# A change to a kernel

A Trainium2 kernel in Tile for eight cores. Each change is traced through the code before it is run; then its result is given, and at the end why.

## The inputs

From the reference program:

~~~python
D_MODEL = 1024
BATCH = 1
SEQ = 2048
DEPTH = 1
MIX_WIDTH = D_MODEL
ATT_WIDTH = MIX_WIDTH // 2
RWKV_WIDTH = MIX_WIDTH - ATT_WIDTH
HD_ATT = 64
H_ATT = ATT_WIDTH // HD_ATT
HD_RWKV = 64
H_RWKV = RWKV_WIDTH // HD_RWKV
Q_LORA = 256
KV_LATENT = 128
IDX_HEADS = 8
IDX_DIM = 64
TOPK_MAX = 256
Q_BLOCK = 128
NUM_BUCKETS = 32
MAX_DISTANCE = 128
DECAY_LORA = 64
AAA_LORA = 64
GATE_LORA = 160
GN_EPS = 64e-5
ATT_COLS = Q_LORA + KV_LATENT + IDX_DIM + IDX_HEADS
RWKV_COLS = 3 * RWKV_WIDTH + DECAY_LORA + AAA_LORA + GATE_LORA
IN_COLS = ATT_COLS + RWKV_COLS
D_FF = -(-8 * D_MODEL // 768) * 256
NORM_EPS = 1e-6
kernel_name = "hybrid_dsa_rwkv7_sandwich_adaln"
~~~

The reference program's inputs, by name, type and shape, before any split over the cores:

~~~text
x: bfloat16 [1, 2048, 1024]
c: bfloat16 [1, 1024]
rel_bias: bfloat16 [32, 8]
ada_w: bfloat16 [1, 1024, 6144]
ada_b: bfloat16 [1, 6144]
mix_pre_norm: bfloat16 [1, 1024]
mix_post_norm: bfloat16 [1, 1024]
ffn_pre_norm: bfloat16 [1, 1024]
ffn_post_norm: bfloat16 [1, 1024]
w_in: bfloat16 [1, 1024, 2280]
q_norm: bfloat16 [1, 256]
w_uq: bfloat16 [1, 256, 8, 64]
w_idx_q: bfloat16 [1, 256, 8, 64]
kv_norm: bfloat16 [1, 128]
idx_k_norm: bfloat16 [1, 64]
w_uk: bfloat16 [1, 8, 128, 64]
w_uv: bfloat16 [1, 8, 128, 64]
mu_shift: bfloat16 [1, 1824]
w0: bfloat16 [1, 512]
w_decay_up: bfloat16 [1, 64, 512]
a0: bfloat16 [1, 512]
w_aaa_up: bfloat16 [1, 64, 512]
w_gate_up: bfloat16 [1, 160, 512]
k_k: bfloat16 [1, 512]
k_a: bfloat16 [1, 512]
r_k: bfloat16 [1, 8, 64]
ln_x_gain: bfloat16 [1, 512]
ln_x_bias: bfloat16 [1, 512]
w_out: bfloat16 [1, 1024, 1024]
w_ffn_gate: bfloat16 [1, 1024, 2816]
w_ffn_up: bfloat16 [1, 1024, 2816]
w_ffn_down: bfloat16 [1, 2816, 1024]
~~~

## The kernel

This version passes the check below. Parts that the changes do not touch are left out, as marked.

~~~python
import contextlib
import ml_dtypes
import numpy as np
import concourse.bass as bass
import concourse.tile as tile
from concourse import mybir
from concourse.kernels.custom_comms.mesh import tile_mesh_allgather_device, tile_mesh_alltoall_device
F32 = mybir.dt.float32
BF = mybir.dt.bfloat16
FH = mybir.dt.float16
FR = mybir.dt.float32r
AF = mybir.ActivationFunctionType
OP = mybir.AluOpType
AX = mybir.AxisListType
GROUPS = [list(range(8))]
ALL8 = ("core_a", "core_b", "hbm")
NBIS = 13
DFF = 2816
NFT = DFF // 128
def input_shard_spec():
    return {"ada_w": (None, None, ALL8), "ada_b": (None, ALL8)}
def _t5_bucket(rel):
    nf = np.maximum(rel, 1).astype(np.float32)
    large = 16 + (np.log(nf / np.float32(16)) / np.float32(np.log(8.0)) * np.float32(16)).astype(np.int32)
    return np.where(rel < 16, rel, np.minimum(large, 31))
def _consts():
    p = np.arange(128)
    hh, ii = p // 16, p % 16
    cols = {}
    cols["ident"] = np.eye(128)
    dup = np.zeros((128, 128))
    dup[p % 64, p] = 1
    cols["dup"] = dup
    cols["blk1"] = blk = (p[:, None] // 64 == p[None] // 64).astype(np.float64)
    cols["mlow"] = blk * (p[:, None] > p[None])
    cols["mup"] = blk * (p[:, None] < p[None])
    cols["mupi"] = blk * (p[:, None] <= p[None])
    D = np.zeros((128, 8, 128))
    for j in range(8):
        D[p, j, 16 * j + ii] = 1
    cols["D"] = D.reshape(128, 1024)
    cols["R"] = D.transpose(2, 1, 0).reshape(128, 1024)
    E = np.zeros((128, 16))
    E[p, p % 16] = 1
    cols["E"] = E
    F = np.zeros((128, 8))
    F[p, p // 16] = 1
    cols["F"] = F
    hs = np.zeros((128, 2))
    hs[p, p // 64] = 1
    cols["hsel"] = hs
    sel = np.zeros((128, 2, 64))
    for par in range(2):
        sel[64 * par + np.arange(64), par, np.arange(64)] = 1
    cols["sel"] = sel.reshape(128, 128)
    cols["ones"] = np.ones((128, 128))
    off, n = {}, 0
    for k, v in cols.items():
        off[k] = (n, v.shape[1])
        n += v.shape[1]
    arr = np.concatenate(list(cols.values()), 1).astype(np.float32)
    return arr, off
class Arena:
    def __init__(self, pool, base, size):
        self.pool, self.cur, self.end, self.tags = pool, base, base + size, {}
    def __call__(self, shape, dt, name, tag=None, bufs=1, size=0):
        tag = tag or name
        if tag not in self.tags:
            n = mybir.dt.size(dt)
            for d in shape[1:]:
                n *= d
            n = max(size, (n + 31) // 32 * 32)
            self.tags[tag] = self.cur, bufs
            self.cur += n * bufs
            assert self.cur <= self.end, (name, self.cur, self.end)
        off, bufs = self.tags[tag]
        return self.pool.tile(shape, dt, name=name, tag=tag, bufs=bufs, offset=off)
def kernel(tc, ins, outs):
    with contextlib.ExitStack() as es:
        _kernel(tc, ins, outs, es)
def _kernel(tc, ins, outs, es):
    nc = tc.nc
    pid = nc.partition_id()
    V, S, G, PE = nc.vector, nc.scalar, nc.gpsimd, nc.tensor
    dma = nc.sync.dma_start
    def mm(out, lhsT, rhs, start, stop):
        PE.matmul(out, lhsT, rhs, start=start, stop=stop, skip_group_check=True)
    carr, coff = _consts()
    cdram = nc.inline_tensor(carr.astype(ml_dtypes.bfloat16), name="kconst_b")
    c32 = np.zeros((128, 54), np.float32)
    c32[:, :16] = np.arange(16)
    c32[:, 16:48] = 2.0 ** -np.arange(32)
    c32[:, 48:54] = [256.0, 1536.5, 1.0, -1.0, 0.0, 1.0]
    cdram32 = nc.inline_tensor(c32, name="kconst_f")
    rtab = np.zeros((8, 128, 2), np.float32)
    for r in range(8):
        rtab[r, :, 0] = r
        rtab[r, :, 1] = float(r > 0)
    rdram = nc.inline_tensor(rtab, name="kconst_r")
    v = np.arange(383)
    rel = 255 - v
    oh = np.zeros((32, 383), np.float32)
    oh[_t5_bucket(np.maximum(rel, 0)), v] = 1
    oh[31, :] -= 1
    ohdram = nc.inline_tensor(oh.astype(ml_dtypes.bfloat16), name="kconst_oh")
    big = es.enter_context(tc.sbuf_pool(name="big", bufs=1))
    pp = es.enter_context(tc.psum_pool(name="pp", bufs=1))
    KB = 1024
    cp = Arena(big, 0 * KB, 44 * KB)
    attw = Arena(big, 44 * KB, 28 * KB)
    qsE = Arena(big, 72 * KB, 12 * KB)
    qs = Arena(big, 84 * KB, 56 * KB)
    qsB = Arena(big, 178 * KB, 28 * KB)
    rkA = Arena(big, 72 * KB, 8 * KB)
    rkB = Arena(big, 80 * KB, 28 * KB)
    rkP = Arena(big, 80 * KB, 8 * KB)
    rkC = Arena(big, 92 * KB, 16 * KB)
    scA = Arena(big, 108 * KB, 32 * KB)
    early = Arena(big, 140 * KB, 38 * KB)
    ew = Arena(big, 178 * KB, 12 * KB)
    ixS = Arena(big, 116 * KB, 8 * KB)
    ixr = Arena(big, 124 * KB, 4 * KB)
    ck = Arena(big, 194 * KB, 12 * KB)
    cr = Arena(big, 140 * KB, 28 * KB)
    cs = Arena(big, 168 * KB, 30 * KB)
    wk2 = Arena(big, 128 * KB, 12 * KB)
    fwA = Arena(big, 140 * KB, 25 * KB)
    fwX = Arena(big, 108 * KB, 16 * KB)
    fwW = Arena(big, 165 * KB, 40 * KB)
    fwD = Arena(big, 72 * KB, 55 * KB)
    fwO = Arena(big, 165 * KB, 32 * KB)
    PSB = {"ps": (0, 4), "wide": (0, 2), "acc": (8192, 1), "tp": (10240, 1), "r": (12288, 2), "acc2": (12288, 1), "tp2": (14336, 1)}
    def ps(tag="ps", dt=F32):
        off, bufs = PSB[tag]
        n = (512 if dt == F32 else 1024) * (2 if tag == "wide" else 1)
        return pp.tile([128, n], dt, name="ps_" + tag, tag=tag, bufs=bufs, offset=off)
    pos = {}
    def load_rows(part, dst, names, q):
        n = 0
        for name in names:
            src = ins[name]
            if len(src.shape) == 3:
                src = src.rearrange("o h d -> o (h d)")
            ln = src.shape[1]
            full, rem = ln // 128, ln % 128
            if full:
                q.dma_start(out=dst[n:n + full, :], in_=src[:, 0:full * 128].rearrange("o (a p) -> (o a) p", p=128))
            if rem:
                q.dma_start(out=dst[n + full:n + full + 1, 0:rem], in_=src[:, full * 128:ln])
            pos[name] = (part, n)
            n += full + (1 if rem else 0)
        return n
    tabw = cp([1, 8], F32, "tabw")
    V.memset(tabw[:], 0.0)
    S.activation(tabw[:, 0:1], tabw[:, 1:2], AF.Exp)
    crow = cp([14, 128], BF, "crow")
    load_rows(0, crow, ["c", "ada_b"], nc.scalar)
    kb = cp([128, carr.shape[1]], BF, "kb")
    nc.scalar.dma_start(out=kb[:, 0:256], in_=cdram[:, 0:256])
    ada = qs([128, 8, 768], BF, "ada")
    adv = ins["ada_w"][0].rearrange("(k p) c -> p k c", p=128)
    for kt in range(0, 8, 2):
        dma(out=ada[:, kt:kt + 2, :], in_=adv[:, kt:kt + 2, :])
    vrow = [cp([128, 128], BF, f"vrow{i}") for i in range(2)]
    for i in range(2):
        G.memset(vrow[i][:], 0.0)
    load_rows(0, vrow[0], ["mix_pre_norm", "idx_k_norm", "kv_norm", "q_norm"], nc.sync)
    xc = qs([128, 2, 1024], BF, "xc")
    xi = cp([128, 2, 1024], BF, "xi")
    xcv = ins["x"].rearrange("o (r t p) d -> p (o r) t d", r=8, t=2)
    xiv = ins["x"].rearrange("o (t q r) d -> q t (o r) d", t=2, r=8)
    for t in range(2):
        dma(out=xc[:, t, :], in_=xcv[:, bass.ds(pid, 1), t, :].rearrange("q o d -> q (o d)"))
    watt = qs([128, 8, 464], BF, "watt")
    win = ins["w_in"][0].rearrange("(k p) c -> p k c", p=128)
    for kt in range(0, 8, 4):
        dma(out=watt[:, kt:kt + 4, 8:464], in_=win[:, kt:kt + 4, 0:456])
    for t in range(2):
        dma(out=xi[:, t, :], in_=xiv[:, t, bass.ds(pid, 1), :].rearrange("q o d -> q (o d)"))
    kf = cp([128, c32.shape[1]], F32, "kf")
    dma(out=kf[:], in_=cdram32[:, :])
    rt = cp([128, 2], F32, "rt")
    dma(out=rt[:], in_=rdram[bass.ds(pid, 1), :, :].rearrange("o p c -> p (o c)"))
    xp = cp([8, 128], BF, "xp")
    dma(out=xp[:], in_=ins["x"][0, bass.ds((pid * 256 + 2047) % 2048, 1), :].rearrange("o (a p) -> (o a) p", p=128))
    wuq = qsE([128, 2, 512], BF, "wuq")
    wuk = qsE([128, 8, 64], BF, "wuk")
    rb = qsE([32, 8], BF, "rb")
    ohw = qsE([32, 376], BF, "ohw")
    rbw = qsE([32, 16 * 129], BF, "rbw")
    V.memset(rbw[:], 0.0)
    ones32 = cp([128, 128], F32, "ones32")
    V.memset(ones32[:], 1.0)
    wiq = qs([128, 2, 512], BF, "wiq")
    wrk = early([128, 8, 1824], BF, "wrk")
    wdu = early([128, 512], BF, "wdu")
    wgu = early([128, 2, 512], BF, "wgu")
    wuv = attw([128, 8, 64], BF, "wuv")
    def K(name):
        a, n = coff[name]
        return kb[:, a:a + n]
    identb = K("ident")
    id32 = cp([128, 128], F32, "id32")
    V.tensor_copy(id32[:], identb)
    ident32 = id32[:]
    ident16 = cp([128, 128], FH, "ident16")
    V.tensor_copy(ident16[:], identb)
    smask = cp([128, 1024], BF, "smask")
    G.memset(smask[:], 1.0)
    G.memset(smask[:].rearrange("p (c t) -> p c t", t=64)[:, :, 0], 0.0)
    nhalf = cp([128, 16], F32, "nhalf")
    G.memset(nhalf[:], -0.5)
    def rsqrt(out, in_):
        n = 1
        for d in in_.shape[1:]:
            n *= d
        G.tensor_tensor(out, in_, nhalf[:in_.shape[0], :n], op=OP.pow)
    def C(name, i=0, n=1):
        part, o = pos[name]
        return cv[:, 128 * part + o + i:128 * part + o + i + n]
    def row_stat(src, npart, ncol, inv_n, eps, out, tag):
        junk = cp([128, 1024], BF, "junk", bufs=1)
        S.activation(junk[:npart, :ncol], src, AF.Square, accum_out=out)
        V.tensor_scalar(out, out, inv_n, eps, op0=OP.mult, op1=OP.add)
        rsqrt(out, out)
    def rst(tag="rs", bufs=4):
        return cp([128, 1], F32, tag, bufs=bufs)
    def norm_x(xt, tag):
        rs = rst(tag, 1)
        row_stat(xt, 128, 1024, 1.0 / 1024, 1e-6, rs[:], tag)
        xn = qsB([128, 1024], F32, "xn" + tag)
        V.tensor_scalar(xn[:], xt, rs[:], None, op0=OP.mult)
        return xn
    pst = ps("ps", BF)
    PE.transpose(pst[:, :14], crow[:], identb[0:14, 0:14])
    ccol = cp([128, 14], F32, "ccol")
    V.tensor_copy(ccol[:], pst[:, :14])
    th = cp([128, 8], F32, "th")
    S.activation(th[:], ccol[:, 0:8], AF.Tanh, scale=0.5)
    sc32 = cp([128, 8], F32, "sc32")
    V.scalar_tensor_tensor(sc32[:], th[:], 1.0, ccol[:, 0:8], op0=OP.add, op1=OP.mult)
    V.tensor_scalar(sc32[:], sc32[:], 0.5, None, op0=OP.mult)
    schl = cp([128, 8, 2], FH, "schl")
    V.tensor_copy(schl[:, :, 0], sc32[:])
    V.tensor_tensor(schl[:, :, 1], sc32[:], schl[:, :, 0], op=OP.subtract)
    psm = ps()
    for kt in range(8):
        for j in range(6):
            mm(psm[:, 2 * j:2 * j + 2], ada[:, kt, 128 * j:128 * j + 128], schl[:, kt, :], kt == 0 and j == 0, kt == 7)
    mod_my = cp([128, 6], F32, "mod_my")
    V.tensor_reduce(mod_my[:], psm[:, 0:12].rearrange("p (j t) -> p j t", t=2), axis=AX.X, op=OP.add)
    V.tensor_tensor(mod_my[:], mod_my[:], ccol[:, 8:14], op=OP.add)
    mod = cp([128, 8, 6], F32, "mod")
    tile_mesh_allgather_device(tc, mod[:], mod_my[:], "R p f -> S p R f", replica_groups=GROUPS)
    modv = mod[:].rearrange("p r j -> p (r j)")
    V.tensor_copy(wiq[0:1, 0, 0:8], mod[0:1, :, 0])
    V.tensor_copy(wuq[0:1, 0, 0:8], mod[0:1, :, 0])
    V.tensor_copy(wrk[0:1, 0:6, 0], mod[0:1, 0:6, 0])
    V.tensor_copy(kb[0:1, 256:264], mod[0:1, :, 0])
    load_rows(1, vrow[1], ["w0", "a0", "k_k", "k_a", "r_k", "ln_x_gain", "ln_x_bias", "mu_shift", "ffn_pre_norm", "mix_post_norm", "ffn_post_norm"], nc.sync)
    dma(out=wiq[:], in_=ins["w_idx_q"][0].rearrange("(k p) h d -> p k (h d)", p=128))
    dma(out=kb[:, 256:], in_=cdram[:, 256:])
    dma(out=wuq[:], in_=ins["w_uq"][0].rearrange("(k p) h d -> p k (h d)", p=128))
    dma(out=wuk[:], in_=ins["w_uk"][0].rearrange("h c d -> c h d"))
    dma(out=rb[:], in_=ins["rel_bias"][:, :])
    dma(out=ohw[:], in_=ohdram[:, bass.ds(7 - pid, 376)])
    for kt in range(6):
        dma(out=wrk[:, kt, :], in_=win[:, kt, 456:2280])
    cv = cp([128, 256], F32, "cv")
    cvb = cp([128, 16], BF, "cvb")
    def load_cv(part):
        pst2 = ps("tp", BF)
        PE.transpose(pst2[:, :128], vrow[part][:], identb)
        V.tensor_copy(cv[:, 128 * part:128 * part + 128], pst2[:, :128])
        if part == 0:
            V.tensor_copy(cvb[:], pst2[:, :16])
    load_cv(0)
    xns = {}
    for nm, xx in (("c", xc), ("i", xi)):
        for t in range(2):
            xns[nm, t] = norm_x(xx[:, t, :], nm + str(t))
    s_m = cp([128, 8], F32, "s_m")
    V.scalar_tensor_tensor(s_m[:], modv[:, 8:16], 1.0, C("mix_pre_norm", 0, 8), op0=OP.add, op1=OP.mult)
    hi_hi = qs([128, 8, 256], FH, "hi_hi")
    hi_lo = qsB([128, 8, 256], FH, "hi_lo")
    hc_hi = early([128, 8, 257], FH, "hc_hi")
    hc_lo = qsB([128, 8, 256], FH, "hc_lo")
    def norm_T(nm, hi, lo, coloff):
        for q in range(4):
            p = ps()
            for k in range(2):
                for t in range(2):
                    PE.transpose(p[:, 256 * k + 128 * t:256 * k + 128 * t + 128], xns[nm, t][:, 128 * (2 * q + k):128 * (2 * q + k) + 128], ident32)
            for k in range(2):
                kt = 2 * q + k
                h32 = qs([128, 256], F32, "h32", bufs=4)
                if kt % 4 != 3:
                    S.activation(h32[:], p[:, 256 * k:256 * k + 256], AF.Identity, bias=modv[:, kt:kt + 1], scale=s_m[:, kt:kt + 1])
                else:
                    V.tensor_scalar(h32[:], p[:, 256 * k:256 * k + 256], s_m[:, kt:kt + 1], modv[:, kt:kt + 1], op0=OP.mult, op1=OP.add)
                hs = hi[:, kt, coloff:coloff + 256]
                G.tensor_copy(hs, h32[:])
                V.tensor_tensor(lo[:, kt, :], h32[:], hs, op=OP.subtract)
    norm_T("c", hc_hi, hc_lo, 1)
    ikn = cp([128, 1], F32, "ikn")
    pik = ps("tp")
    mm(pik[:, 0:2], K("dup"), cvb[:, pos["idx_k_norm"][1]:pos["idx_k_norm"][1] + 2], True, True)
    V.tensor_copy(ikn[:], pik[:, 0:1])
    kv_my = qs([128, 768], FH, "kv_my")
    pkv = [ps("r"), ps("r")]
    for kt in range(8):
        for t in range(2):
            for lo in (0, 1):
                l = hc_lo[:, kt, 128 * t:128 * t + 128] if lo else hc_hi[:, kt, 1 + 128 * t:129 + 128 * t]
                mm(pkv[t][:, 0:192], l, watt[:, kt, 264:456], lo == 0 and kt == 0, lo == 1 and kt == 7)
    kss = cp([128, 4], F32, "kss")
    for t in range(2):
        junk = cp([128, 1024], BF, "junk", bufs=1)
        S.activation(junk[:, 0:64], pkv[t][:, 128:192], AF.Square, scale=0.125, accum_out=kss[:, 2 * t:2 * t + 1])
        S.activation(junk[:, 0:128], pkv[t][:, 0:128], AF.Square, scale=128.0 ** -0.5, accum_out=kss[:, 2 * t + 1:2 * t + 2])
    V.tensor_scalar(kss[:], kss[:], 1e-6, None, op0=OP.add)
    rsqrt(kss[:], kss[:])
    for t in range(2):
        p = pkv[t]
        ri, rk = kss[:, 2 * t:2 * t + 1], kss[:, 2 * t + 1:2 * t + 2]
        ikd = qs([128, 2, 64], F32, "ikd", bufs=2)
        V.tensor_scalar(ikd[:], p[:, 128:192].unsqueeze(1).to_broadcast([128, 2, 64]), ri, None, op0=OP.mult)
        V.tensor_scalar(kv_my[:, 256 + 128 * t:384 + 128 * t], p[:, 0:128], rk, None, op0=OP.mult)
        p2 = ps("acc")
        PE.transpose(p2[:, 0:128], ikd[:].rearrange("p a b -> p (a b)"), ident32)
        ik32 = qs([128, 128], F32, "ik32", bufs=2)
        S.activation(ik32[:], p2[:, 0:128], AF.Copy, scale=ikn[:])
        sl = kv_my[:, 512 + 128 * t:640 + 128 * t]
        V.tensor_copy(sl, ik32[:])
        V.tensor_tensor(sl[64:128], ik32[64:128, :], sl[64:128], op=OP.subtract)
        p3 = ps("tp", FH)
        PE.transpose(p3[:, 0:128], kv_my[:, 256 + 128 * t:384 + 128 * t], ident16[:])
        V.tensor_copy(kv_my[:, 128 * t:128 * t + 128], p3[:, 0:128])
    kvg = cp([128, 8, 768], FH, "kvg")
    tile_mesh_allgather_device(tc, kvg[:], kv_my[:], "R p f -> S p R f", replica_groups=GROUPS)
    for T in (wrk[0:1, 6:8, 0], wdu[0:1, 0:2], wgu[0:1, 0, 0:2], wuv[0:1, 0, 0:2]):
        G.tensor_copy(T, kvg[0:1, 7, 0:2])
    for kt in range(6, 8):
        dma(out=wrk[:, kt, :], in_=win[:, kt, 456:2280])
    dma(out=wdu[0:64, :], in_=ins["w_decay_up"][0])
    dma(out=wdu[64:128, :], in_=ins["w_aaa_up"][0])
    dma(out=wgu[:, 0, :], in_=ins["w_gate_up"][0, 0:128, :])
    dma(out=wgu[0:32, 1, :], in_=ins["w_gate_up"][0, 128:160, :])
    dma(out=wuv[:], in_=ins["w_uv"][0].rearrange("h c d -> c h d"))
    norm_T("i", hi_hi, hi_lo, 0)
    xpr = rst("xpr", 1)
    pxp = ps("r", BF)
    PE.transpose(pxp[:, 0:8], xp[:], identb[0:8, 0:8])
    xpT = cp([128, 8], F32, "xpT")
    V.tensor_copy(xpT[:], pxp[:, 0:8])
    xsq = cp([128, 8], F32, "xsq")
    V.tensor_tensor(xsq[:], xpT[:], xpT[:], op=OP.mult)
    pxs = ps("r")
    mm(pxs[:, 0:8], ones32[:], xsq[:], True, True)
    V.tensor_reduce(xpr[:], pxs[:, 0:8], axis=AX.X, op=OP.add)
    V.tensor_scalar(xpr[:], xpr[:], 1.0 / 1024, 1e-6, op0=OP.mult, op1=OP.add)
    rsqrt(xpr[:], xpr[:])
    V.tensor_scalar(xpT[:], xpT[:], xpr[:], None, op0=OP.mult)
    hp = cp([128, 8], F32, "hp")
    V.tensor_tensor(hp[:], xpT[:], s_m[:], op=OP.mult)
    V.tensor_tensor(hp[:], hp[:], modv[:, 0:8], op=OP.add)
    V.tensor_scalar(hc_hi[:, :, 0], hp[:], rt[:, 1:2], None, op0=OP.mult)
    V.tensor_copy(watt[:, :, 0:8], watt[:, :, 456:464])
    cq_hi = qsE([128, 2, 256], FH, "cq_hi")
    cq_lo = qs([128, 2, 256], FH, "cq_lo")
    iqT = attw([128, 2, 8, 128], FH, "iqT")
    iqlo = attw([64, 2, 8, 128], FH, "iqlo")
    qaT = attw([128, 2, 8, 128], FH, "qaT")
    kvg8 = cp([128, 1], F32, "kvg8")
    V.tensor_scalar(kvg8[:], C("kv_norm"), 0.125, None, op0=OP.mult)
    aiw = cp([128, 2, 8], F32, "aiw")
    sgs, cqns, ps0 = [], [], []
    for t in range(2):
        p = ps()
        ps0.append(p)
        for kt in range(8):
            for lo in (0, 1):
                l = (hi_lo if lo else hi_hi)[:, kt, 128 * t:128 * t + 128]
                mm(p[:, 0:264], l, watt[:, kt, 0:264], lo == 0 and kt == 0, lo == 1 and kt == 7)
    rqs = cp([128, 2], F32, "rqs")
    for t in range(2):
        junk = cp([128, 1024], BF, "junk", bufs=1)
        S.activation(junk[:, 0:256], ps0[t][:, 8:264], AF.Square, scale=1.0 / 16, accum_out=rqs[:, t:t + 1])
    V.tensor_scalar(rqs[:], rqs[:], 1e-6, None, op0=OP.add)
    rsqrt(rqs[:], rqs[:])
    for t in range(2):
        p = ps0[t]
        cqn = qs([128, 256], F32, "cqn", bufs=2)
        V.tensor_scalar(cqn[:], p[:, 8:264], rqs[:, t:t + 1], None, op0=OP.mult)
        cqns.append(cqn)
    for t in range(2):
        p5 = ps()
        for k in range(2):
            PE.transpose(p5[:, 128 * k:128 * k + 128], cqns[t][:, 128 * k:128 * k + 128], ident32)
        for k in range(2):
            cqT = qs([128, 128], F32, "cqT", bufs=4)
            V.tensor_scalar(cqT[:], p5[:, 128 * k:128 * k + 128], C("q_norm", k), None, op0=OP.mult)
            S.activation(cq_hi[:, k, 128 * t:128 * t + 128], p5[:, 128 * k:128 * k + 128], AF.Copy, scale=C("q_norm", k))
            V.tensor_tensor(cq_lo[:, k, 128 * t:128 * t + 128], cqT[:], cq_hi[:, k, 128 * t:128 * t + 128], op=OP.subtract)
        sg = cp([128, 8], F32, "sg", bufs=2)
        sgs.append(sg)
        V.tensor_scalar(sg[:], ps0[t][:, 0:8], 0.0, 2.0, op0=OP.is_ge, op1=OP.mult)
        V.tensor_scalar(sg[:], sg[:], -1.0, None, op0=OP.add)
        V.tensor_tensor(aiw[:, t, :], ps0[t][:, 0:8], sg[:], op=OP.mult)
    iq32s, iqhls, iqls = [], [], []
    for t in range(2):
        p6 = ps()
        for i, (a, k) in enumerate(((cq_hi, 0), (cq_hi, 1), (cq_lo, 0), (cq_lo, 1))):
            mm(p6[:], a[:, k, 128 * t:128 * t + 128], wiq[:, k, :], i == 0, i == 3)
        iq32 = qs([128, 8, 64], F32, "iq32", bufs=2)
        V.tensor_tensor(iq32[:], p6[:].rearrange("p (h d) -> p h d", h=8), aiw[:, t, :].unsqueeze(2).to_broadcast([128, 8, 64]), op=OP.mult)
        iqhl = qs([128, 8, 2, 64], FH, "iqhl", bufs=2)
        S.copy(iqhl[:], iq32[:].unsqueeze(2).to_broadcast([128, 8, 2, 64]))
        iql = qs([128, 8, 64], FH, "iql", bufs=2)
        V.tensor_tensor(iql[:], iq32[:], iqhl[:, :, 0, :], op=OP.subtract)
        iqhls.append(iqhl)
        iqls.append(iql)
    for t in range(2):
        p7 = ps("ps", FH)
        for h in range(8):
            PE.transpose(p7[:, 128 * h:128 * h + 128], iqhls[t][:, h].rearrange("p a b -> p (a b)"), ident16[:])
        S.copy(iqT[:, t].rearrange("p j (h i) -> p j h i", h=8), p7[:].rearrange("p (h j i) -> p j h i", h=8, j=8))
        p8 = ps("ps", FH)
        for h in range(8):
            PE.transpose(p8[0:64, 128 * h:128 * h + 128], iqls[t][:, h, :], ident16[:])
        V.tensor_copy(iqlo[:, t].rearrange("p j (h i) -> p j h i", h=8), p8[0:64].rearrange("p (h j i) -> p j h i", h=8, j=8))
    wukT = qsE([128, 4, 128], BF, "wukT")
    pw = ps("ps", BF)
    for a in range(4):
        PE.transpose(pw[:, 128 * a:128 * a + 128], wuk[:, 2 * a:2 * a + 2, :].rearrange("p h d -> p (h d)"), identb)
    S.copy(wukT[:].rearrange("p a c -> p (a c)"), pw[:, 0:512])
    for a in range(4):
        p = ps()
        for k in range(2):
            mm(p[:, 0:256], wuq[:, k, 128 * a:128 * a + 128], cq_hi[:, k, :], k == 0, k == 1)
        qT = qsE([128, 256], FH, "qT", bufs=2)
        S.copy(qT[:], p[:, 0:256])
        p2s = [ps(), ps()]
        for e in range(2):
            h = 2 * a + e
            mm(p2s[e][:, 0:256], wukT[64 * e:64 * e + 64, a, :], qT[64 * e:64 * e + 64, :], True, True)
            S.activation(qaT[:, :, :, 16 * h:16 * h + 16].rearrange("p t j i -> p (t j) i"), p2s[e][:, 0:256].rearrange("p (j i) -> p j i", i=16), AF.Copy, scale=kvg8[:])
    G.tensor_copy(rbw[:].rearrange("p (i x) -> p i x", x=129)[:, :, 0:128:16], rb[:].unsqueeze(1).to_broadcast([32, 16, 8]))
    pb = ps()
    for i in range(16):
        mm(pb[:, 0:256], rbw[:, 128 * i:128 * i + 128], ohw[:, 120 - 8 * i:376 - 8 * i], i == 0, i == 15)
    Bt = attw([128, 256], FH, "Bt")
    S.copy(Bt[:], pb[:, 0:256])
    def proj(i, m):
        p = ps("r")
        for kt in range(8):
            mm(p[:m, 0:257], wrk[:, kt, 128 * i:128 * i + m], hc_hi[:, kt, :], kt == 0, kt == 7)
        return p
    load_cv(1)
    omu = cp([128, 15], F32, "omu")
    V.tensor_scalar(omu[:], C("mu_shift", 0, 15), -1.0, 1.0, op0=OP.mult, op1=OP.add)
    def shifted(i, m, out):
        p = proj(i, m)
        s1 = ew([128, 257], F32, "s1", bufs=1)
        S.activation(s1[:m], p[:m, 0:257], AF.Copy, scale=C("mu_shift", i)[:m])
        V.scalar_tensor_tensor(out, p[:m, 1:257], omu[:m, i:i + 1], s1[:m, 0:256], op0=OP.mult, op1=OP.add)
    wa = early([128, 256], FH, "wa")
    shifted(12, 128, wa[:])
    S.activation(wa[0:64, :], wa[0:64, :], AF.Tanh)
    gd = early([128, 2, 256], FH, "gd")
    for i, m in ((0, 128), (1, 32)):
        shifted(13 + i, m, gd[:m, i, :])
        S.activation(gd[:m, i, :], gd[:m, i, :], AF.Tanh, scale=0.5)
        V.tensor_scalar(gd[:m, i, :], gd[:m, i, :], 0.5, 0.5, op0=OP.mult, op1=OP.add)
    A4 = [128, 4, 256]
    Rt = rkA(A4, BF, "Rt")
    Vt = ew(A4, BF, "Vt")
    gT = rkA(A4, BF, "gT")
    bv = rkA(A4, BF, "bv")
    tokV = rkA([128, 2, 4, 128], BF, "tokV")
    At, Kt, Btl, Kh, Bh = [ck(A4, BF, nm) for nm in ("At", "Kt", "Btl", "Kh", "Bh")]
    GC = cp([128, 4, 4], F32, "GC")
    hw0 = cp([128, 8], F32, "hw0")
    V.tensor_scalar(hw0[:, 0:4], C("w0", 0, 4), 0.5, None, op0=OP.mult)
    V.tensor_scalar(hw0[:, 4:8], C("a0", 0, 4), 0.5, None, op0=OP.mult)
    ka = cp([128, 8], F32, "ka")
    V.tensor_scalar(ka[:, 0:4], C("k_a", 0, 4), 0.5, None, op0=OP.mult)
    V.tensor_scalar(ka[:, 4:8], C("k_a", 0, 4), -0.5, 1.0, op0=OP.mult, op1=OP.add)
    CD = -0.5 * float(np.exp(-0.5))
    k_ = ew(A4, FH, "k_")
    kk = ew(A4, FH, "kk")
    kk2 = ew(A4, BF, "kk2", tag="kk2")
    tha = ew(A4, FH, "tha")
    ld = rkB(A4, F32, "ld")
    L = rkB(A4, F32, "L")
    lp = rkB(A4, F32, "lp")
    Gf = rkB(A4, BF, "Gf")
    Gi = rkB(A4, BF, "Gi")
    Gp = rkB(A4, BF, "Gp")
    r_ = rkB(A4, FH, "r_")
    t1 = rkB(A4, FH, "t1")
    k2 = rkB(A4, FH, "k2")
    bb = rkB(A4, FH, "bb")
    rkk = rkB(A4, BF, "rkk")
    pnt = ps("r")
    for a in range(4):
        shifted(4 + a, 128, k_[:, a, :])
        V.tensor_scalar(kk[:, a, :], k_[:, a, :], C("k_k", a), None, op0=OP.mult)
        S.activation(kk2[:, a, :], kk[:, a, :], AF.Square)
        for t in range(2):
            mm(pnt[:, 8 * t + 2 * a:8 * t + 2 * a + 2], kk2[:, a, 128 * t:128 * t + 128], K("hsel"), True, True)
    ninv = cp([128, 16], F32, "ninv")
    V.tensor_scalar(ninv[:], pnt[:, 0:16], 1e-24, None, op0=OP.max)
    rsqrt(ninv[:], ninv[:])
    nex = ew([128, 16, 64], FH, "nex", tag="kk2")
    G.tensor_scalar(ninv[:], ninv[:], -1.0, None, op0=OP.mult)
    G.tensor_copy(nex[:], ninv[:].unsqueeze(2).to_broadcast([128, 16, 64]))
    for a in range(4):
        pz = ps("r")
        mm(pz[:, 0:256], wdu[0:64, 128 * a:128 * a + 128], wa[0:64, :], True, True)
        S.activation(ld[:, a, :], pz[:, 0:256], AF.Tanh, scale=0.5, bias=hw0[:, a:a + 1])
        pa = ps("r")
        mm(pa[:, 0:256], wdu[64:128, 128 * a:128 * a + 128], wa[64:128, :], True, True)
        S.activation(tha[:, a, :], pa[:, 0:256], AF.Tanh, scale=0.5, bias=hw0[:, 4 + a:5 + a])
        V.tensor_scalar(t1[:, a, :], tha[:, a, :], ka[:, a:a + 1], ka[:, 4 + a:5 + a], op0=OP.mult, op1=OP.add)
    f2 = lambda T: T[:].rearrange("p a t -> p (a t)")
    V.tensor_scalar(f2(ld), f2(ld), CD, CD, op0=OP.mult, op1=OP.add)
    V.tensor_tensor_scan(f2(L), smask[:], f2(ld), 0.0, op0=OP.mult, op1=OP.add)
    S.activation(f2(Gf), f2(L), AF.Exp)
    S.activation(f2(Gi), f2(L), AF.Exp, scale=-1.0)
    G.tensor_tensor(f2(lp), f2(L), f2(ld), op=OP.subtract)
    S.activation(f2(Gp), f2(lp), AF.Exp)
    S.activation(GC[:], L[:].rearrange("p a (c t) -> p a c t", t=64)[:, :, :, 63], AF.Exp)
    V.tensor_tensor(f2(k2), f2(k_), f2(t1), op=OP.mult)
    V.tensor_scalar(f2(tha), f2(tha), -0.5, -0.5, op0=OP.mult, op1=OP.add)
    for a in range(4):
        shifted(a, 128, r_[:, a, :])
    for a in range(4):
        shifted(8 + a, 128, Vt[:, a, :])
    for half in range(2):
        pkn = ps("r")
        for a in (2 * half, 2 * half + 1):
# ... lines 543 to 547 left out
    V.tensor_tensor(f2(bb), f2(kk), f2(tha), op=OP.mult)
    V.tensor_tensor(f2(At), f2(kk), f2(Gp), op=OP.mult)
    V.tensor_tensor(f2(Btl), f2(bb), f2(Gi), op=OP.mult)
    V.tensor_tensor(f2(Kt), f2(k2), f2(Gi), op=OP.mult)
    V.tensor_tensor(f2(Rt), f2(r_), f2(Gf), op=OP.mult)
    c4 = lambda T: T[:].rearrange("p a (c t) -> p (a c) t", t=64)
    gcb = GC[:].rearrange("p a c -> p (a c)").unsqueeze(2).to_broadcast([128, 16, 64])
    G.tensor_tensor(c4(Bh), c4(Btl), gcb, op=OP.mult)
    G.tensor_tensor(c4(Kh), c4(Kt), gcb, op=OP.mult)
    for a in range(4):
        V.tensor_scalar(rkk[:, a, :], r_[:, a, :], C("r_k", a), None, op0=OP.mult)
    G.tensor_tensor(f2(rkk), f2(rkk), f2(k2), op=OP.mult)
# ... lines 560 to 577 left out
    PQ = rkP([64, 4, 8, 128], BF, "PQ")
    DG = cr([128, 2, 8, 64], BF, "DG")
# ... lines 580 to 589 left out
    def v4(p):
        return p[:].rearrange("p (a n) -> p a n", a=4)
    P4 = [128, 4, 128]
    grp = {}
    def chunk_group(cpi, par):
        sl = lambda T, a: T[64 * par:64 * par + 64, a, 128 * cpi:128 * cpi + 128]
        tk = lambda nm, a: tok[nm][:, cpi, a, 64 * par:64 * par + 64]
        def four(f):
            p = ps("r")
            for a in range(4):
                f(p[:, 128 * a:128 * a + 128], a)
            return p
        def masked(lh, rh, mask, dst):
            p = four(lambda o, a: mm(o, sl(lh, a), sl(rh, a), True, True))
            V.tensor_tensor(dst[:], v4(p), K(mask).unsqueeze(1).to_broadcast(P4), op=OP.mult)
            return dst
        gi = 2 * cpi + par
        NT = masked(Btl, At, "mup", cr(P4, BF, "NT0", bufs=2))
        N = cr(P4, BF, "N0", bufs=2)
# ... lines 609 to 613 left out
        X = cr(P4, BF, "X", bufs=4)
# ... lines 615 to 620 left out
        for k in range(6):
# ... lines 622 to 627 left out
            X = Xn
            if k < 5:
# ... lines 630 to 632 left out
                if k < 4:
# ... lines 634 to 636 left out
                    N = Nn
                NT = NTn
# ... lines 639 to 655 left out
        FT = rkC([64, 4, 128], BF, f"FT{gi}")
# ... lines 657 to 684 left out
    V.tensor_scalar(itmp[:], itmp[:], 1024.0, -1e-30, op0=OP.add, op1=OP.mult)
    V.tensor_scalar(itm2[:], itm2[:], rt[:, 0:1], -1e30, op0=OP.is_gt, op1=OP.mult)
    V.tensor_tensor(pen[:, 1, :], itmp[:], itm2[:], op=OP.add)
    def keyaps(base, k0, n):
        r = []
        k = k0
        while k < k0 + n:
            if k % 256 == 0 and k0 + n - k >= 256:
                m = (k0 + n - k) // 256
                r.append((k - k0, 256 * m, kvg[:, k // 256:k // 256 + m, base:base + 256]))
                k += 256 * m
            else:
                r.append((k - k0, 128, kvg[:, k // 256, base + k % 256:base + k % 256 + 128]))
                k += 128
        return r
# ... lines 700 to 702 left out
    def idx_scores(t):
# ... lines 704 to 722 left out
        B = Bs[:, t:t + 1]
# ... lines 724 to 728 left out
    def bisect(t):
        ZE, ZS = 1e-26, 2.0 ** -88
# ... lines 731 to 735 left out
        B = Bs[:, t:t + 1]
        stp = cp([128, 32], F32, f"stp{t}")
        def junk():
            return scA([128, 2048], BF, "cjunk1", tag="cjunk") if t else bj0([128, 1024], BF, "cjunk0")
        def count():
            jk = junk()
            if t:
                jka = scA([128, 2048], BF, "cjunk2", tag="sc2")
                S.activation(jka[:, :na], score[t][:, nd:], AF.Sign, bias=tt_[:], scale=-1.0, accum_out=sgn[:])
            V.tensor_scalar(jk[:, :nd], score[t][:, :nd], tt_[:], 0.0, op0=OP.is_ge, op1=OP.add, accum_out=cnt[:])
            if t:
                V.scalar_tensor_tensor(cnt[:], cnt[:], 2.0, sgn[:], op0=OP.mult, op1=OP.subtract)
# ... lines 748 to 761 left out
        V.tensor_tensor(tt_[:], w[:], sc[:], op=OP.mult)
        V.tensor_scalar(stp[:], kf[:, 16:48], sc[:], None, op0=OP.mult)
        for it in range(2, NBIS):
            count()
# ... lines 766 to 776 left out
        oh8 = cp([128, 8], F32, f"oh8_{t}")
        V.scalar_tensor_tensor(oh8[:], kf[:, 0:8], cnt[:], v8[:], op0=OP.is_equal, op1=OP.mult)
        V.tensor_reduce(kth[:], oh8[:], axis=AX.X, op=OP.add)
        if t == 0:
# ... lines 781 to 785 left out
    XB = cs([64, 8, 128], BF, "XB", bufs=2)
    G.memset(XB[:, :, 64:128], 0.0)
    G.tensor_copy(XB[:, :, 0:64], ident32[0:64, 0:64].unsqueeze(1).to_broadcast([64, 8, 64]))
    for c in range(4):
# ... lines 790 to 797 left out
        XB = XBn
# ... lines 799 to 815 left out
    Sc = rkB([64, 4, 512], BF, "Sc", tag="lp")
    V.tensor_copy(Sc[:, 0, :], Sall[:, bass.ds(pid, 1), :].rearrange("p o n -> p (o n)"))
    for c in range(3):
        p = ps("r")
# ... lines 820 to 824 left out
    for cpi in range(2):
# ... lines 826 to 843 left out
        V.tensor_scalar(va[:], va[:], 1.0 / 64, 64e-5, op0=OP.mult, op1=OP.add)
        rsqrt(va[:], va[:])
        yn = cs([128, 8, 64], FH, "yn", tag="XB")
        V.tensor_tensor(yn[:], yc[:], va[:].unsqueeze(2).to_broadcast([128, 8, 64]), op=OP.mult)
# ... lines 848 to 861 left out
    def attention(t, j):
# ... lines 863 to 868 left out
        ops = ps("acc" + sfx)
        for un in range(nu):
# ... lines 871 to 893 left out
            for b in range(nk // 128):
                kb_ = k0 // 128 + b
                mm(ops[:, 128 * un:128 * un + 128], pT[:, 128 * b:128 * b + 128], kvg[:, kb_ // 2, 256 + 128 * (kb_ % 2):384 + 128 * (kb_ % 2)], un == 0 and b == 0, b == nk // 128 - 1)
        osb = cp([128, 128], FH, "osb", bufs=2)
        wn = cp([128, 2], F32, "wn", bufs=3)
# ... lines 899 to 915 left out
    def out_heads(t):
        for a in range(4):
            p = ps()
            for e in range(2):
                mm(p[64 * e:64 * e + 64, 0:128], wuv[:, 2 * a + e, :], oT[:, 2 * a + e, 128 * t:128 * t + 128], True, True)
            S.copy(yT[:, a, 128 * t:128 * t + 128], p[:, 0:128])
# ... lines 922 to 930 left out
    def bcast_rows(col, nm):
        o = fwA([128, 1024], BF, nm)
        for q in range(2):
            p = ps("r")
            for k in range(4):
                dg = cp([128, 128], FH, "dg", bufs=2)
                V.tensor_scalar(dg[:], identb, col[:, 4 * q + k:4 * q + k + 1], None, op0=OP.mult)
                mm(p[:, 128 * k:128 * k + 128], K("ones"), dg[:], True, True)
            S.copy(o[:, 512 * q:512 * q + 512], p[:])
        return o
# ... lines 941 to 943 left out
    hfT = fwA([128, 8, 256], FH, "hfT")
    wo = ins["w_out"][0].rearrange("(k p) c -> p k c", p=128)
    wots = []
    for k in range(0, 8, 2):
        wot = fwX([128, 2, 1024], BF, "wot", bufs=4)
        dma(out=wot[:], in_=wo[:, k:k + 2, :])
        wots.append(wot)
    def post(pq, resid, gv, out):
# ... lines 952 to 957 left out
        r = rst("rsp", 2)
        rsqrt(r[:], ss[:, 0:1])
        for q in range(2):
            tmp = fwA([128, 512], F32, "tmp", bufs=2)
            V.scalar_tensor_tensor(tmp[:], pq[q][:], r[:], gv[:, 512 * q:512 * q + 512], op0=OP.mult, op1=OP.mult)
            V.tensor_tensor(out[:, 512 * q:512 * q + 512], tmp[:], resid[:, 512 * q:512 * q + 512], op=OP.add)
    def mix_out(t):
        pmx = [ps("ps"), ps("ps")]
        for k in range(8):
            l = yT[:, k, 128 * t:128 * t + 128] if k < 4 else yrc[:, k - 4, 128 * t:128 * t + 128]
            for q in range(2):
                mm(pmx[q][:], l, wots[k // 2][:, k % 2, 512 * q:512 * q + 512], k == 0, k == 7)
        post(pmx, xi[:, t, :], gmv, x1[:, t, :])
        rs = rst("rsx", 2)
        row_stat(x1[:, t, :], 128, 1024, 1.0 / 1024, 1e-6, rs[:], "rsx")
# ... lines 973 to 987 left out
    mix_out(0)
    wgv = ins["w_ffn_gate"][0].rearrange("(k p) c -> p k c", p=128)
    wuv_ = ins["w_ffn_up"][0].rearrange("(k p) c -> p k c", p=128)
    wdv = ins["w_ffn_down"][0].rearrange("(k p) c -> p k c", p=128)
    actT = fwD([128, NFT, 256], FH, "actT")
    wts = []
    for f in range(0, NFT, 2):
        wg2 = fwW([128, 8, 256], BF, "wg2", tag="ws", bufs=10)
        dma(out=wg2[:], in_=wgv[:, :, 128 * f:128 * f + 256])
        wu2 = fwW([128, 8, 256], BF, "wu2", tag="ws", bufs=10)
        dma(out=wu2[:], in_=wuv_[:, :, 128 * f:128 * f + 256])
        wd2 = fwD([128, 2, 1024], BF, "wd2", tag="wd2", bufs=11)
        G.dma_start(out=wd2[:], in_=wdv[:, f:f + 2, :])
        wts.append((wg2, wu2, wd2))
    def gate_up(f, c0, nc_):
        wg2, wu2, wd2 = wts[f // 2]
        e = f % 2
        p = ps()
        for kt in range(8):
            mm(p[:, 0:nc_], wg2[:, kt, 128 * e:128 * e + 128], hfT[:, kt, c0:c0 + nc_], kt == 0, kt == 7)
        for kt in range(8):
            mm(p[:, 256:256 + nc_], wu2[:, kt, 128 * e:128 * e + 128], hfT[:, kt, c0:c0 + nc_], False, kt == 7)
        sl_ = fwA([128, 256], F32, "sl_", bufs=3)
        S.activation(sl_[:, :nc_], p[:, 0:nc_], AF.Tanh, scale=0.5)
        V.scalar_tensor_tensor(sl_[:, :nc_], sl_[:, :nc_], 1.0, p[:, 0:nc_], op0=OP.add, op1=OP.mult)
        V.scalar_tensor_tensor(actT[:, f, c0:c0 + nc_], sl_[:, :nc_], 0.5, p[:, 256:256 + nc_], op0=OP.mult, op1=OP.mult)
    def down(f, t, pf):
        for q in range(2):
            mm(pf[q][:], actT[:, f, 128 * t:128 * t + 128], wts[f // 2][2][:, f % 2, 512 * q:512 * q + 512], f == 0, f == NFT - 1)
# ... lines 1017 to 1035 left out
    for t, pf in ((0, pf0), (1, pf1)):
# ... lines 1037 to 1044 left out
        for q in range(2):
            dma(out=ov[:, t, :, 512 * q:512 * q + 512], in_=og[q][:])
~~~

## The check

Each version is built for the chip and then run in the instruction-level simulator with its race detector on. The run must end, and the outputs must be finite and agree with the reference within bounds. A version can fail by a data race, a semaphore race, a deadlock, NaN or inf, wrong values, a read of memory that it has not written, or a refusal by the build. The simulator fills memory that was never written with NaN and refuses most reads of bytes that still belong to an earlier tile. Tile gives a tile its slot at its first write; tiles of one tag take their slots in the order in which the code first writes them, while other ready work may be reordered; a deadlock over slots is found when the kernel is built.

## Change 1, to the kernel above

~~~diff
--- before.py
+++ after.py
@@ -214,7 +214,7 @@
         n = 1
         for d in in_.shape[1:]:
             n *= d
-        G.tensor_tensor(out, in_, nhalf[:in_.shape[0], :n], op=OP.pow)
+        G.tensor_scalar(out, in_, -0.5, None, op0=OP.pow)
     def C(name, i=0, n=1):
         part, o = pos[name]
         return cv[:, 128 * part + o + i:128 * part + o + i + n]
~~~

### Trace

1. The diff has one hunk, inside `rsqrt(out, in_)`. `G.tensor_tensor(out, in_, nhalf[...], op=OP.pow)` becomes `G.tensor_scalar(out, in_, -0.5, None, op0=OP.pow)`. The engine, output and first input stay. The second SBUF input `nhalf` gives way to an immediate. No pool tag, PSUM bank or shape changes. The printed callers are `row_stat`, `kss`, `xpr`, `rqs`, `ninv`, `va` and `post`.

2. Does the value change? The old exponent was written by `G.memset(nhalf[:], -0.5)` on a [128, 16] F32 tile, so every element was exactly -0.5. The Trainium skill says for the Vector engine that an instruction immediate is fp32, and -0.5 is exact in fp32. The first call in `norm_x` computes x^-0.5 on [128, 1]. `kss` does it on [128, 4], and `ninv` on [128, 16]. The arithmetic intended is the same in each, so no wrong value comes from the operand itself.

3. Can a base be zero or negative? `row_stat` adds 1e-6 by `V.tensor_scalar(out, out, inv_n, eps, op0=OP.mult, op1=OP.add)`. `kss` and `rqs` add 1e-6, and `xpr` does too. `ninv` is clamped with `1e-24, None, op0=OP.max`, giving at most 1e12 after the power. `va` adds 64e-5. The base `ss` in `post` is partly left out, and its value is the same before and after. NaN or inf is not newly introduced.

4. Shapes: the old call needed `in_` to match `nhalf[:rows, :n]`, with n = 1, 2, 4, 8 or 16 in the calls whose shape is visible. A scalar form broadcasts over any free shape. The locals `n` and `d` are still computed but are used nowhere, which is harmless.

5. Does dropping the `nhalf` read open an ordering hole? The memset still runs and `nhalf` is no longer read in the printed text. It is a `cp` tile with its own tag and 16 * 4 = 64 bytes, and its arena offset is unchanged, so no neighbour moves. The remaining dependencies are the V or S write of `in_`, the G pow, then a V or G reader. For `ninv`, V max is followed by G pow, then `G.tensor_scalar(ninv[:], ninv[:], -1.0, None, op0=OP.mult)`. Tile derives waits from tile accesses for each, and in every call but the one in `post` out equals in on the same elements. No race or slot cycle follows.

6. Memory placement: GpSimd may not touch PSUM. `xpr`, `kss`, `rqs` and `ninv` are `cp` or `rst` SBUF tiles. In `post`, `r` comes from `rst` and `ss[:, 0:1]` has its allocation left out, but the old G instruction read it as well. The access itself is unaltered.

7. Is `pow` accepted in the tensor-scalar instruction on GpSimd? The kernel shows `G.tensor_scalar` only with `op0=OP.mult`, and pow only through `G.tensor_tensor`. The Trainium skill does not say which ALU operations GpSimd takes in the scalar form. The only direct evidence is the surrounding code.

8. That code is shaped around the missing form. `kss` is handled by `V.tensor_scalar(kss[:], kss[:], 1e-6, None, op0=OP.add)` and then a separate pow, although a two-op scalar instruction has a free second slot. `ninv` takes a pow and then a separate G multiply by -1.0, where one scalar instruction with pow then mult would serve. A constant tile `nhalf` of -0.5 exists only to supply a tensor exponent. Each choice costs an instruction or a second input, in a kernel that elsewhere fuses `op0`/`op1` pairs often. This fits an operation legal in the tensor-tensor form on this engine and refused in the scalar form. It does not prove it: the tensor form may be mere habit.

9. Step 8 reaches every call alike, and the first, in `norm_x`, is met while the kernel is built. If the form is refused, nothing runs. If it is accepted, steps 2 to 6 leave nothing else to fail.

10. Weighing: races, hangs, uninitialised reads and values are closed by the unchanged operands and by the exact -0.5. The one open risk is the legality of immediate pow on GpSimd, certain on every schedule if present. The forecast leans narrowly to a refusal by the build.

Verdict before the run: the build refuses it (chance of passing: 42 in 100).

### Result

The version was refused by the build.

~~~text
AssertionError: tensor_scalar on nc.gpsimd: op0=pow and op1=bypass must each be one of bypass, add, subtract, mult, max, min, is_equal, is_gt, is_ge, is_le, is_lt, the Pool engine's TENSOR_SCALAR op set (neuron-cc: NCC_IXCG966 "Instruction engine check failed (Pool)"; a bit-vector op pair is a Vector-engine-only form there, NCC_IBIR766). not_equal and the bit-vector ops run on nc.vector.tensor_scalar; divide, pow, mod and abs_max on neither engine's tensor_scalar
~~~

## Why change 1 failed

Another version passed the same check. Against the failing version (the hunks that bear on the fault; 5 others are left out):

~~~diff
--- before.py
+++ after.py
@@ -214,7 +209,7 @@
         n = 1
         for d in in_.shape[1:]:
             n *= d
-        G.tensor_scalar(out, in_, -0.5, None, op0=OP.pow)
+        G.tensor_tensor(out, in_, nhalf[:in_.shape[0], :n], op=OP.pow)
     def C(name, i=0, n=1):
         part, o = pos[name]
         return cv[:, 128 * part + o + i:128 * part + o + i + n]
~~~

The changed line in `rsqrt`, `G.tensor_scalar(out, in_, -0.5, None, op0=OP.pow)`, asks the Pool engine for a tensor_scalar with `op0=pow`. The message gives the rule: on `nc.gpsimd`, `op0` and `op1` must each be one of bypass, add, subtract, mult, max, min, is_equal, is_gt, is_ge, is_le, is_lt. The call gives no `op1`, which the message shows as bypass, and that is in the set; `pow` is not, so an assertion stops the build. The message names no call. In printed order the first is in `norm_x`, through `row_stat`, so that is the likely one. The value, shapes and memories play no part.

The rule comes from the message, not from a skill page. The passing kernel had the same exponent, but as a second tensor: `nhalf`, filled by `G.memset(nhalf[:], -0.5)`, read by `G.tensor_tensor(..., op=OP.pow)`. That is a different instruction, and the tensor_scalar check does not apply to it.

The hunk of the repair shown above restores exactly that line. It removes the refused instruction and so cures the fault instead of hiding it. The message adds that pow runs on neither engine's tensor_scalar, so moving the line to `nc.vector` would not have helped.

On a chip. The build refuses this version, so no program exists and nothing reaches a chip.

The trace in hindsight. Step 7 asked the deciding question and step 8 answered it by inference: pow appears in the printed code only through `G.tensor_tensor`, with a constant tile kept to supply the exponent. That was a guess from the code's shape, as the step itself said; the message confirms its conclusion. Step 8 is false where it says "one scalar instruction with pow then mult would serve" for `ninv`: by the message no tensor_scalar takes pow at all. In its `kss` remark the second slot is indeed free, but by the message it could not have taken pow. Step 10's "The one open risk is the legality of immediate pow" is settled by the result. Step 6 left the allocation of `ss` open, and the refusal does not settle it. No second fault was named.

To carry over. When an edit moves an ALU operation from tensor_tensor to tensor_scalar on Pool, check the operation against the op set of the new instruction: `pow` is accepted with a tensor exponent and refused in the scalar form.
